# A change to a kernel

A Trainium2 kernel in raw Bass. Each change is traced through the code before it is run; then its result is given, and at the end why.

## The inputs

From the reference program:

~~~python
D_MODEL = 1024
BATCH = 1
SEQ = 256
DEPTH = 1
DEC_BATCH = 1
DEC_SEQ = 1024
PAST_LEN = 256
GRID_W = 64
N_HEADS = 8
HEAD_DIM = 64
V_DIM = 2 * HEAD_DIM
ATTN_WIDTH = N_HEADS * V_DIM
D_HYENA = D_MODEL // 2
HYENA_ORDER = 2
FILTER_EMB = 33
FILTER_HIDDEN = 64
D_FF = 4 * D_MODEL
ROPE_THETA = 10000.0
EPS = 1e-6
Q_BLOCK = 128
DECAY_TARGET = 1e-2
FAST_DECAY_PCT = 0.3
SLOW_DECAY_PCT = 1.5
Q_COLS = N_HEADS * 2 * HEAD_DIM
K_COLS = N_HEADS * 2 * HEAD_DIM
V_COLS = N_HEADS * V_DIM
HY_COLS = 3 * D_HYENA
GATE_COLS = 2 * D_MODEL
IN_COLS = Q_COLS + K_COLS + V_COLS + HY_COLS + GATE_COLS
SPLITS = (Q_COLS, Q_COLS + K_COLS, Q_COLS + K_COLS + V_COLS, Q_COLS + K_COLS + V_COLS + HY_COLS)
kernel_name = "diff_hyena_prefix_dit_step"
~~~

The reference program's inputs, by name, type and shape:

~~~text
x_prompt: float32 [1, 256, 1024]
x_sample: float32 [1, 1024, 1024]
cache_k: float32 [1, 1, 256, 8, 2, 64]
cache_v: float32 [1, 1, 256, 8, 128]
c: float32 [1, 1024]
c_ctx: float32 [1024]
w_ada: float32 [1, 1024, 6144]
b_ada: float32 [1, 6144]
norm1_g: float32 [1, 1024]
norm2_g: float32 [1, 1024]
w_in: float32 [1, 1024, 6656]
lam_q1: float32 [1, 64]
lam_k1: float32 [1, 64]
lam_q2: float32 [1, 64]
lam_k2: float32 [1, 64]
attn_subln_g: float32 [1, 128]
conv_w: float32 [1, 3, 1536]
conv_b: float32 [1, 1536]
filt_w1: float32 [1, 33, 64]
filt_b1: float32 [1, 64]
filt_w2: float32 [1, 64, 64]
filt_b2: float32 [1, 64]
filt_w3: float32 [1, 64, 2048]
filt_freq: float32 [1, 64]
hy_bias: float32 [1, 2, 512]
w_br_attn: float32 [1, 1024, 1024]
w_br_hy: float32 [1, 512, 1024]
w_out: float32 [1, 1024, 1024]
w_up: float32 [1, 1024, 4096]
w_down: float32 [1, 4096, 1024]
final_g: float32 [1024]
~~~

## The kernel

This version passes the check below. Parts that the changes do not touch are left out, as marked.

~~~python
from contextlib import ExitStack, contextmanager
import math
import numpy as np
import concourse.bass as bass
from concourse import mybir
F32 = mybir.dt.float32
F32R = mybir.dt.float32r
ALU = mybir.AluOpType
ACT = mybir.ActivationFunctionType
AX = mybir.AxisListType
P = 128
D = 1024
KD = D // P
CTX, LAT, PAST = 256, 1024, 256
# ... lines 15 to 21 left out
CH = 512
CHT = CH // P
# ... lines 24 to 33 left out
class Room:
    def __init__(self, nc, name, ctx):
        self.nc, self.name, self.ctx, self.sems, self.clears = nc, name, ctx, [], False
    def sb(self, name, shape, dt=F32):
        return self.ctx.enter_context(self.nc.sbuf_tensor(f"{self.name}_{name}", shape, dt))
    def bank(self, name):
# ... lines 40 to 44 left out
    def sem(self, name):
        self.sems.append(self.nc.alloc_semaphore(name=f"{self.name}_{name}"))
        return self.sems[-1]
# ... lines 48 to 59 left out
def products(pe, out, w_hi, w_lo, x_hi, x_lo, first, last, loose=False):
    pe.matmul(out, w_hi, x_hi, start=first, stop=False, skip_group_check=loose)
    pe.matmul(out, w_hi, x_lo, start=False, stop=False, skip_group_check=loose)
    return pe.matmul(out, w_lo, x_hi, start=False, stop=last, skip_group_check=loose)
def tiles(c):
    at, m = CHUNKS[c]
# ... lines 66 to 76 left out
def stage_heads(nc, g, h_hi, h_lo, ahead_at, ahead_hi, ahead_lo):
# ... lines 78 to 85 left out
    with stage(nc, "hd") as st:
        st.clears = True
# ... lines 88 to 114 left out
        bank = [st.bank(f"b{i}") for i in range(8)]
# ... lines 116 to 197 left out
        def _(act):
# ... lines 199 to 217 left out
            for n in range(N_QK):
# ... lines 219 to 224 left out
                for c, (at, m) in enumerate(CHUNKS):
                    to = at + PAST if n % 2 and c else at
# ... lines 227 to 267 left out
        def _(pe):
# ... lines 269 to 283 left out
            for n in range(NB):
                for group in value_groups(n):
                    pe.wait_ge(evac, o + len(group) - 8)
                    for kq in range(QUARTERS):
                        if group[0] == 0:
                            pe.wait_ge(lo_done, N_QK + n * QUARTERS + kq + 1 - AHEAD)
                        for x, t in enumerate(group):
                            tok = slice(t * P, (t + 1) * P)
# ... lines 292 to 343 left out
def unit_keys(u):
    return (0, CTX) if u % UNITS < CTX_Q else (CTX, PAST + LAT)
def key_chunks(n):
    return [(at, min(512, n - at)) for at in range(0, n, 512)]
def block_groups(u):
    nb = unit_keys(u)[1] // P
    return [(at, min(TBLOCKS, nb - at)) for at in range(0, nb, TBLOCKS)]
# ... lines 351 to 356 stand in the diff
    FIRST_OUTS = NC
    STEPS = ALL_UNITS + 2
    AHEAD = 2
    HY_V_AT = (HEADS - 1) * UNITS + 1
    assert OUTS == FIRST_OUTS + ALL_UNITS + 1
# ... lines 362 to 370 stand in the diff
        def in_turns(name, n):
            spare_at.append(st.place())
            return [st.sb(f"{name}{s}", [P, n], F32R) for s in range(2)]
# ... lines 374 to 376 left out
        st.sb("first", [P, 4 * KD * P])
# ... lines 378 to 403 left out
        def _(sp):
# ... lines 405 to 419 left out
            for u in range(STEPS):
# ... lines 421 to 438 left out
                if u >= 2 and r in (UNITS // 2 - 1, UNITS - 1):
                    half = r // (UNITS // 2)
# ... lines 441 to 471 left out
        def _(pe):
# ... lines 473 to 489 left out
            def qk_maps(u):
                h, col = u // UNITS, u % UNITS * P
# ... lines 492 to 545 left out
        def _(act):
# ... lines 547 to 551 left out
            def evacuate(x):
# ... lines 553 to 562 left out
                for skip, size, shift in parts:
                    to = at + skip + shift
# ... lines 565 to 619 left out
        def _(dve):
# ... lines 621 to 640 left out
            def weigh_left(n):
                dve.wait_ge(middle, n + 1)
                for col, to, m in AT:
                    ins = dve.scalar_tensor_tensor(out=conv[:, to], in0=pad[n % 2][:, col - 1:col - 1 + m],
                                                   scalar=cw[:, n, 0:1], in1=conv[:, to], op0=ALU.mult, op1=ALU.add)
                ins.then_inc(left, 1)
            def weigh_right(n):
                dve.wait_ge(left, n + 1)
                for col, to, m in AT:
                    ins = dve.scalar_tensor_tensor(out=conv[:, to], in0=pad[n % 2][:, col + 1:col + 1 + m],
# ... lines 651 to 678 left out
LAT_FT, CTX_FT = LAT // P, CTX // P
FTILES = LAT_FT + CTX_FT
HALF_T = [LAT // 2 // P, CTX // 2 // P]
HT = sum(HALF_T)
KU = 4
TAB_SLOTS = 5
SPEC = 3
# ... lines 686 to 692 stand in the diff
PI_F = 3.1415925
def even_tile(j):
    return j < LAT_FT // 2 if j < LAT_FT else j - LAT_FT < CTX_FT // 2
def partner(j):
    return j + 1 if j < LAT_FT // 2 else j + LAT_FT // 4
def filter_units():
    ctx = [(LAT_FT + j, c) for j in range(CTX_FT) for c in range(2)]
    low = [j for j in range(LAT_FT) if j % 2 == 0 and j < LAT_FT // 2 or LAT_FT // 2 <= j < 3 * LAT_FT // 4]
    odd, even = ([j for j in low if even_tile(j) == e] for e in (False, True))
# ... lines 702 to 717 left out
def stage_head(nc, g, h_hi, h_lo, h_at):
# ... lines 719 to 728 left out
    H = HALF_T[0]
# ... lines 730 to 738 left out
    with stage(nc, "fd") as st:
        x_at = st.place()
        x_hi, x_lo = (st.sb(f"x{n}", [P, NL, CH], F32R) for n in ("hi", "lo"))
        xc_hi, xc_lo = (st.sb(f"xc{n}", [P, NX, CH], F32R) for n in ("hi", "lo"))
        tab = [st.sb(f"tab{s}", [P, 2, KU, P], F32R) for s in range(TAB_SLOTS)]
# ... lines 744 to 748 left out
        row, half = 4 * T, 4 * CH
        at = h_at
# ... lines 751 to 771 left out
        at = x_at + 4 * NL * CH
# ... lines 773 to 776 left out
        wf = st.sb("wf", [P, 2 * FTILES])
        raw, sg = st.sb("cond", [P, KD, 2]), st.sb("sg", [P, KD, 2])
        lam_s, lam_x = st.sb("lams", [P, 2]), st.sb("lamx", [P, 2])
# ... lines 780 to 785 stand in the diff
        pm = mod_bank[:, 0:FIRST_ADA * 2].rearrange("p (u s) -> p u s", s=2)
        p_ada = mod_bank[:, ADA_N:2 * ADA_N]
        lam_bank = p_ada
        p_sum = bank[2][:, 0:SUM_N]
        (net_in, cond_in, w3_in, late_in, decay_c, decay_l, cleared, made_const, sig, done, lam_mm, lam_e, fb_done, net_mm,
         net_pre, net_y, net_h, w3_sum, w3_h, w3_l, f_h, f_l) = (st.sem(x) for x in (
            "net_in", "cond_in", "w3_in", "late_in", "decay_c", "decay_l", "cleared", "made_const", "sig", "done", "lam_mm",
            "lam_e", "fb_done", "net_mm", "net_pre", "net_y", "net_h", "w3_sum", "w3_h", "w3_l", "f_h", "f_l"))
        (taps, mixed, made, split_hi, spec_mm, scaled, crossed, step_done, ada_mm, ada_row, ada_turn, mod_done, a_done,
         nothing) = (st.sem(x) for x in (
            "taps", "mixed", "made", "split_hi", "spec_mm", "scaled", "crossed", "step_done", "ada_mm", "ada_row",
            "ada_turn", "mod_done", "a_done", "nothing"))
        (squared, token_sums, var_done, std_done, rstd_done, spread, r_done, xa_done, shifted, h_h, h_l) = (
            st.sem(x) for x in ("squared", "token_sums", "var_done", "std_done", "rstd_done", "spread", "r_done", "xa_done",
                                "shifted", "h_h", "h_l"))
        low0 = [st.sem(f"low0_{p}") for p in range(PAIRS)]
        low1_ctx, low1_odd, low1_even = (st.sem(f"low1_{n}") for n in ("ctx", "odd", "even"))
        stream_in = [st.sem(f"stream_in{s}") for s in range(STREAM)]
        ada_in = [st.sem(f"ada_in{s}") for s in range(2)]
        row_in = [st.sem(f"row_in{k}") for k in range(KD)]
# ... lines 806 to 811 stand in the diff
        w_hi, w_lo = ([st.over(f"w{x}{j}", w_at[j] + i * 4 * KD * P, [P, KD, P], F32R) for j in range(2)]
                      for i, x in enumerate(("hi", "lo")))
        block = st.block()
# ... lines 815 to 834 left out
        def time_tile(p, i):
            return 2 * (p - 1 if p else PAIRS - 1) + i
# ... lines 837 to 888 left out
        def _(sp):
# ... lines 890 to 907 left out
            for dst, src in ((emb, g.d["emb"]), (w1, g.d["filt_w1"]), (vec, g.d["filt_vec"]), (w2, g.d["filt_w2"])):
                sp.dma_start(dst[:], src).then_inc(net_in, 16)
# ... lines 910 to 915 stand in the diff
            load_ada(1)
            load_x(0)
# ... lines 918 to 965 left out
        def _(pool):
            def load_table(m):
                used = slice(0, len(operands(m % M)))
                pool.dma_start(tab[m % TAB_SLOTS][:, :, used], g.d["filt_tab"][m % M][:, :, used]
                               ).then_inc(tab_in[m % TAB_SLOTS], 16)
# ... lines 971 to 1016 left out
        def _(pe):
# ... lines 1018 to 1031 left out
            def token_sum(k):
                pe.wait_ge(squared, k + 1)
                x = stream[k % STREAM]
                for q in range(STRIPS):
# ... lines 1036 to 1041 stand in the diff
                    pe.wait_ge(mixed, s)
                if o == 0:
                    pe.wait_ge(f_l, 1 + (p + 1) // 2)
                else:
                    pe.wait_ge(w3_l, 2)
                for i in range(2):
                    tile = slice(time_tile(p, i) * P, (time_tile(p, i) + 1) * P)
                    for f, w, start, stop in ((f_hi, w3_hi, True, False), (f_hi, w3_lo, False, False),
# ... lines 1050 to 1055 stand in the diff
            def layer(n, i):
                at, m = NET_CH[i]
                w, x = (w1[:], emb) if n == 0 else (w2[:], h[0:HID])
                if n:
                    pe.wait_ge(net_h, i + 1)
                pe.matmul(bank[i][:, 0:m], w, x[:, at:at + m], start=True, stop=True).then_inc(net_mm, 1)
            def unit(m):
                o, u = m // M, m % M
                pe.wait_ge(tab_in[m % TAB_SLOTS], 16 * (m // TAB_SLOTS + 1))
                t_hi, t_lo = (tab[m % TAB_SLOTS][:, i] for i in range(2))
# ... lines 1066 to 1151 left out
        def _(act):
# ... lines 1153 to 1157 left out
            def sine(n, i):
# ... lines 1159 to 1193 left out
            def shift(k):
                act.wait_ge(xa_done, k + 1)
                dst = x_row[k] if k in POOL_LOWS else h_hi[:, k]
                for s, (at, m) in enumerate(SEGS):
                    ins = act.activation(dst[:, at:at + m], x_row[k][:, at:at + m], ACT.Identity,
                                         bias=g.mod[:, k, s:s + 1])
# ... lines 1200 to 1298 left out
        def _(dve):
            steps = [0]
            def step(ins):
                ins.then_inc(step_done, 1)
                steps[0] += 1
                dve.wait_ge(step_done, steps[0])
# ... lines 1305 to 1327 left out
            def pair(s):
# ... lines 1329 to 1338 left out
                for i in range(2):
                    for d in range(2):
                        ins = dve.tensor_tensor(dst[:, 2 * d + i], tap_bank[2 * i + d][:], decay[:, time_tile(p, i)], ALU.mult)
                ins.then_inc(mixed, 1)
                dve.wait_ge(mixed, s + 1)
                if lat:
# ... lines 1345 to 1352 left out
                    for i in range(2):
                        dve.tensor_tensor(out[:, 2 * i], t[:, 2 * i], t[:, 2 * i + 1], ALU.add)
                        ins = dve.tensor_tensor(out[:, 2 * i + 1], t[:, 2 * i], t[:, 2 * i + 1], ALU.subtract)
# ... lines 1356 to 1367 left out
            def modulations():
                for s in range(2):
                    ins = dve.tensor_tensor(g.mod[:, 0:FIRST_ADA, s], pm[:, :, s], g.bada[:, 0:FIRST_ADA], ALU.add)
# ... lines 1371 to 1373 left out
                for s in range(2):
                    ins = dve.scalar_tensor_tensor(out=a[:, :, s], in0=g.mod[:, KD:2 * KD, s], scalar=1.0, in1=g.n1[:],
# ... lines 1376 to 1391 left out
            def multiply(k):
                dve.wait_ge(row_in[k], 16)
                for s, (at, m) in enumerate(SEGS):
                    x = x_row[k][:, at:at + m]
                    ins = dve.scalar_tensor_tensor(out=x, in0=x, scalar=a[:, k, s:s + 1], in1=acc[:, at:at + m],
                                                   op0=ALU.mult, op1=ALU.mult)
                ins.then_inc(xa_done, 1)
            def lower(k):
                dve.wait_ge(h_h, k + 1)
                for s, (at, m) in enumerate(SEGS):
                    ins = dve.scalar_tensor_tensor(out=h_lo[:, k, at:at + m], in0=x_row[k][:, at:at + m],
# ... lines 1403 to 1472 left out
            cross(M + ODD_UNITS + 4)
            lower(6)
# ... lines 1475 to 1491 stand in the diff
    if u < FWD_U - 1:
        n = u + 1
    elif u == FWD_U - 1:
        n = FWD_RUNS
    elif u < NU - 1:
        n = FWD_RUNS + u - FWD_U + 1
    else:
        n = RUNS
    return o * RUNS + n
ON_Z = HEADS // 2
# ... lines 1502 to 1507 stand in the diff
    with stage(nc, "hy") as st:
        early_at = st.place()
        e_hi, e_lo, o_hi, o_lo = (st.sb(x, [P, HT, CH], F32R) for x in ("ehi", "elo", "ohi", "olo"))
        x2 = st.over("x2", early_at, [P, CHT, T])
        o_first = st.over("o0", early_at + 4 * CHT * T, [P, ON_Z * UNITS, VD])
        assert early_at + 4 * CHT * T + 4 * ON_Z * UNITS * VD <= st.place()
        p_sb = [st.sb(f"p{s}", [P, CH]) for s in range(2)]
        g_from = st.place()
        gc_hi, gc_lo, gs_hi, gs_lo = (st.sb(x, [P, FTILES, CH], F32R) for x in ("gchi", "gclo", "gshi", "gslo"))
        assert all(g_from <= at and at + 4 * T <= st.place() for at in v_at)
        v = [st.over(f"v{c}", at, [P, T]) for c, at in enumerate(v_at)]
        tab = [st.sb(f"tab{s}", [P, 2, KU, P], F32R) for s in range(TAB_SLOTS)]
        spec_at = st.place()
        spec = [st.sb(f"spec{s}", [P, SPEC - s, CH]) for s in range(2)]
# ... lines 1522 to 1534 stand in the diff
        def spectra(j):
            return SPEC if j in (0, LAT_FT) else 2
        def forward_banks(n):
            pair = FWD_PAIR[n // FTILES][n % FTILES]
            return bank[2 * pair], bank[2 * pair + 1]
        @block.sync
        def _(sp):
            def load_spec(n):
                o, j = divmod(n, FTILES)
                if n >= 2:
                    sp.wait_ge(fwd_read, n - 1)
                sp.dma_start(spec[n % 2][:, 0:spectra(j)], g.spec[o, j, :, 0:spectra(j), :]
                             ).then_inc(spec_in[n % 2], 16)
            sp.wait_ge(tab_in[2 * TOGETHER - 1], 16)
            for n in range(2):
# ... lines 1550 to 1556 stand in the diff
            for c in range(2):
                sp.dma_start(x1[c][:], g.convT[CHT + c]).then_inc(x1_in, 16)
            sp.wait_ge(x1_turned, HT)
            for n in range(FTILES, 2 * FTILES):
                load_spec(n)
            sp.wait_ge(runs, RUNS + FWD_RUNS)
            sp.dma_start(x2[:], g.convT[2 * CHT:].rearrange("c p t -> p c t")).then_inc(early_in, 16)
            for h in range(ON_Z):
                sp.dma_start(o_first[:, h * UNITS:(h + 1) * UNITS], g.o[h]).then_inc(early_in, 16)
            sp.wait_ge(early_in, 16 * (1 + ON_Z))
        @block.tensor
        def _(pe):
            def turn_v(n):
                mirror, tile = JOBS[n]
# ... lines 1571 to 1576 left out
            def turn_x1(tile):
                if tile == 0:
                    pe.wait_ge(x1_in, 16 * CHT)
                    pe.wait_ge(fwd_read, FTILES)
                else:
                    pe.wait_ge(zdone, tile)
                for mirror in range(2):
                    for c in range(CHT):
                        mm = pe.transpose(bank[mirror][:, c * P:(c + 1) * P], x1[c][:, stored_columns(mirror, tile)],
                                          g.ident[:])
                mm.then_inc(x1_turned, 1)
            def banks_free(o, j):
                pairs = FWD_PAIR[o]
                if pairs[j] in pairs[:j]:
                    last = max(x for x in range(j) if pairs[x] == pairs[j])
                    pe.wait_ge(fwd_read, o * FTILES + last + 1)
                elif o == 0 and pairs[j] >= 2:
                    pe.wait_ge(z_moved, len(JOBS))
# ... lines 1595 to 1601 stand in the diff
                hi, lo = (e_hi, e_lo) if even_tile(j) == (c == 0) else (o_hi, o_lo)
                unit, at = (2 * j + c, 0) if j < LAT_FT else (FWD_U - 1, 2 * (j - LAT_FT) + c - HALF_T[0])
                m = o * NU + unit
                first = 0 if j < LAT_FT else HALF_T[0]
                pe.wait_ge(tab_in[m % TAB_SLOTS], 16 * (m // TAB_SLOTS + 1))
                t_hi, t_lo = (tab[m % TAB_SLOTS][:, h] for h in range(2))
                for tile in tiles:
                    mm = products(pe, forward_banks(o * FTILES + j)[c][:], t_hi[:, at + tile], t_lo[:, at + tile],
# ... lines 1610 to 1615 stand in the diff
                for j in range(TOGETHER):
                    banks_free(o, j)
                for tile in range(HALF_T[0]):
                    pe.wait_ge(fold_lo, o * HT + tile + 1)
# ... lines 1620 to 1627 left out
                for j in range(TOGETHER, FTILES):
                    banks_free(o, j)
                    if j == LAT_FT:
                        pe.wait_ge(fold_lo, o * HT + HT)
                    tiles = range(HALF_T[0]) if j < LAT_FT else range(HALF_T[0], HT)
# ... lines 1633 to 1665 stand in the diff
                for mirror in range(2):
                    n = 2 * i + mirror
                    act.wait_ge(v_turned, n + 1)
                    act.activation(z[mirror][:, i], bank[4 + n % 4][:], ACT.Copy).then_inc(z_moved, 1)
            def split_fold(n):
                act.wait_ge(folded, n + 1)
                act.activation(e_hi[:, n % HT], scr[n % 2][:, 0], ACT.Copy).then_inc(fold_hi, 1)
                act.activation(o_hi[:, n % HT], scr[n % 2][:, 1], ACT.Copy).then_inc(fold_hi, 1)
            def split_product(n):
                j = n % FTILES
                act.wait_ge(g_ready, n + 1)
                act.activation(gc_hi[:, j], scr[n % 2][:, 0], ACT.Copy).then_inc(g_hi, 1)
                act.activation(gs_hi[:, j], scr[n % 2][:, 2], ACT.Copy).then_inc(g_hi, 1)
# ... lines 1679 to 1683 left out
            for o in range(2):
                for j in range(FTILES):
                    split_product(o * FTILES + j)
                for i in range(HT):
# ... lines 1688 to 1697 stand in the diff
        def _(pool):
            def load_table(m):
                if m < 2 * NU:
                    if m >= TAB_SLOTS:
                        pool.wait_ge(runs, runs_after_unit(m - TAB_SLOTS))
                    pool.dma_start(tab[m % TAB_SLOTS][:], g.d["hy_tab"][m % NU]).then_inc(tab_in[m % TAB_SLOTS], 16)
            def sine_low(n):
# ... lines 1705 to 1720 stand in the diff
                for j in range(FTILES):
                    for u in range(2 * j, min(2 * j + 2, FWD_U)):
                        load_table(o * NU + u + TAB_SLOTS)
                    if j:
                        sine_low(o * FTILES + j - 1)
# ... lines 1726 to 1750 stand in the diff
                if n >= 2:
                    dve.wait_ge(fold_lo, n - 1)
                i = n % HT
                dve.tensor_tensor(scr[n % 2][:, 0], z[0][:, i], z[1][:, i], ALU.add)
                dve.tensor_tensor(scr[n % 2][:, 1], z[0][:, i], z[1][:, i], ALU.subtract).then_inc(folded, 1)
            def fold_low(n):
                dve.wait_ge(fold_hi, 2 * n + 2)
# ... lines 1758 to 1763 stand in the diff
                dve.tensor_tensor(gc_lo[:, j], scr[n % 2][:, 0], gc_hi[:, j], ALU.subtract).then_inc(g_lo, 1)
            for i in range(HT):
                fold(i)
# ... lines 1767 to 1769 left out
            for o in range(2):
                for j in range(FTILES):
# ... lines 1772 to 1778 left out
                    if n >= 2:
                        dve.wait_ge(g_lo, n - 1)
                        dve.wait_ge(gs_low, n - 1)
# ... lines 1782 to 1784 left out
                    dve.tensor_tensor(w[:, 3], c[:], sp_[:, 1], ALU.mult).then_inc(fwd_read, 1)
                    dve.wait_ge(fwd_read, n + 1)
                    dve.tensor_tensor(w[:, 0], w[:, 0], w[:, 1], ALU.subtract)
                    dve.tensor_tensor(w[:, 2], w[:, 2], w[:, 3], ALU.add).then_inc(g_ready, 1)
                    if j:
# ... lines 1790 to 1818 stand in the diff
def stage_merge(nc, g, z, z_at, l0_all, ss_all, early_at, x2, o_first):
    K = HEADS + CHT
    N = HEADS * UNITS
    JOBS = [(m, tile) for tile in range(HT) for m in range(2)]
# ... lines 1823 to 1829 left out
    with stage(nc, "mg") as st:
        st.clears = True
# ... lines 1832 to 1853 left out
        bank = [[st.bank(f"{x}{c}") for c in range(NC)] for x in "ah"]
# ... lines 1855 to 1861 left out
        hi_done, lo_done, sig, mm, gated, summed = (
            st.sem(x) for x in ("hi_done", "lo_done", "sig", "mm", "gated", "summed"))
# ... lines 1864 to 1978 left out
        def _(pe):
# ... lines 1980 to 1994 left out
            def part(n, k, c):
# ... lines 1996 to 2032 left out
        def _(dve):
# ... lines 2034 to 2075 left out
            for n in range(KD):
                dve.wait_ge(sig, n + 1)
                for c, (at, m) in enumerate(CHUNKS):
                    dve.wait_ge(mm, n * NC + c + 1)
                    for h in range(2):
                        part = gate[n % 2][:, h, at:at + m]
# ... lines 2082 to 2102 left out
def up_products():
    begun = [(0, i, g) for i in (1, 2) for g in range(2)]
    first = [(0, i, 0) for i in (5, 6, 3, 7, 4)]
# ... lines 2106 to 2109 left out
    last = [(PAIRS_UP - 1, i, g) for i in (1, 2, 5, 3, 6, 7, 4) for g in range(2)]
# ... lines 2111 to 2113 left out
def down_jobs():
    jobs = []
    for i in range(GROUPS):
        last = i == GROUPS - 1
# ... lines 2118 to 2122 left out
def stage_tail(nc, g, from_at, m_row, rows_to, next_at, next_raw, next_hi, next_lo):
# ... lines 2124 to 2138 left out
    with stage(nc, "tl") as st:
# ... lines 2140 to 2181 left out
        g_hi, g_lo = ([st.over(f"g{x}{s}", slot_at[s + 1] + i * 4 * KD * P, [P, 2, HK, P], F32R) for s in range(3)]
# ... lines 2183 to 2195 left out
        bank = [st.bank(f"b{i}") for i in range(8)]
# ... lines 2197 to 2204 left out
        x_in, hi_done, lo_done, m_h, m_l, mm, added, sq_done, summed, sums, var_done, std_done, rstd_done, diag_done = (
            st.sem(x) for x in ("x_in", "hi_done", "lo_done", "m_h", "m_l", "mm", "added", "sq_done", "summed", "sums",
                                "var_done", "std_done", "rstd_done", "diag_done"))
# ... lines 2208 to 2745 left out
        def _(dve):
# ... lines 2747 to 2798 left out
            def first_lower(p, h):
                hi, lo, _ = f["b21" if h else "b11", p]
                dve.wait_ge(first_h, 2 * p + h + 1)
                dve.tensor_tensor(lo, x1[:, HK * h:HK * h + HK, quad(p)], hi, ALU.subtract).then_inc(first_l, 1)
            def late_lower(name, p):
                hi, lo, src = f[name, p]
# ... lines 2805 to 3005 left out
def build(nc, d, scratch="Internal"):
# ... lines 3007 to 3021 left out
    with stage(nc, "all") as st:
        g.ident = st.sb("ident", [P, P])
# ... lines 3024 to 3030 left out
        with stage(nc, "h") as hs:
            h_at = hs.place()
            h_hi = hs.sb("hi", [P, KD, T], F32R)
            h_lo = hs.sb("lo", [P, KD, T], F32R)
            ahead = stage_head(nc, g, h_hi, h_lo, h_at)
            first = stage_heads(nc, g, h_hi, h_lo, *ahead)
# ... lines 3037 to 3051 left out
    return np.ascontiguousarray(np.stack([u, d], axis=1)).reshape(-1, P, KD, P)
# ... lines 3053 to 3059 left out
    both = np.concatenate(ang, axis=0)
# ... lines 3061 to 3071 left out
    return np.concatenate([f for both in zip(low, high) for f in both])
# ... lines 3073 to 3082 left out
def two_parts(a):
    a = np.ascontiguousarray(a, dtype=np.float32)
    hi = rounded(a)
    return np.ascontiguousarray(np.stack([hi, rounded(a - hi)], axis=2))
def twice(a, axis):
    return np.ascontiguousarray(np.concatenate([a, a], axis=axis))
# ... lines 3089 to 3091 left out
def filter_tables():
    out = []
    for j, c in filter_units():
        L, jj = (LAT, j) if j < LAT_FT else (CTX, j - LAT_FT)
# ... lines 3096 to 3110 left out
def hyena_tables():
    def cs(L, times, freqs, sine):
        ang = math.pi * (times[:, None] + 0.5) * freqs[None, :] / L
        a = np.sin(ang) if sine else np.cos(ang)
        if sine and freqs[0] == 0:
# ... lines 3116 to 3127 stand in the diff
    return np.stack(out).astype(np.float32)
def filter_rows():
    embs, decays = [], []
    bands = (EMB - 1) // 2
    deltas = np.linspace(math.log(1e-2) / 0.3, math.log(1e-2) / 1.5, CH, dtype=np.float32).astype(np.float64)
    for L in (LAT, CTX):
# ... lines 3134 to 3148 left out
def lay_out(i):
# ... lines 3150 to 3152 left out
    a = {
# ... lines 3154 to 3164 left out
        "cache_v": np.ascontiguousarray(i["cache_v"][0, 0].reshape(PAST // P, P, HEADS, VD).transpose(2, 1, 0, 3)),
        "lam": np.concatenate([i["lam_q1"], i["lam_q2"], i["lam_k1"], i["lam_k2"]], axis=1),
        "w_br": units(np.concatenate([i["w_br_hy"][0], i["w_br_attn"][0]], axis=0)),
        "w_tail": np.concatenate([units(i["w_out"][0]), mlp_units(i["w_up"][0], i["w_down"][0])]),
        **filter_rows(), "filt_tab": two_parts(filter_tables()), "hy_tab": two_parts(hyena_tables()),
# ... lines 3170 to 3176 stand in the diff
        "w_v": np.ascontiguousarray(w_in[:, k_end:v_end].reshape(QUARTERS, 2, P, NB, 512).transpose(3, 0, 2, 1, 4)
                                    .reshape(NB * QUARTERS, P, KD, P)),
    }
    return a
_OUTS = {"y": (KD, P, T), "new_k": (HEADS, P, CTX), "new_v": (CTX // P, P, D)}
# ... lines 3182 to 3198 left out
~~~

## The check

Each version is built for the chip and then run in the instruction-level simulator with its race detector on. The run must end, and the outputs must be finite and agree with the reference within bounds. A version can fail by a data race, a semaphore race, a deadlock, NaN or inf, wrong values, a read of memory that it has not written, or a refusal by the build. The simulator fills memory that was never written with NaN and refuses most reads of bytes that still belong to an earlier tile.

## Change 1, to the kernel above

~~~diff
--- before.py
+++ after.py
@@ -351,6 +351,7 @@
 GROUPS_BEFORE = [0]
 for _u in range(ALL_UNITS):
     GROUPS_BEFORE.append(GROUPS_BEFORE[-1] + len(block_groups(_u)))
+FOURTH = LAT // 4
 def stage_attention(nc, g, h_hi, h_lo, w_hi, w_lo, l0_all, ss_all):
     N = U_U + G_U
     OUTS = N * NC
@@ -362,9 +363,12 @@
     PAD = T + 3
     THIRDS = [(0, 432), (432, 424), (856, 424)]
     AT = []
-    for col, tok, m in ((1, 0, CTX), (CTX + 2, CTX, LAT)):
-        AT.append((col, slice(tok, tok + m // 2), m // 2))
-        AT.append((col + m // 2, slice(tok + m - 1, tok + m // 2 - 1, -1), m // 2))
+    AT.append((1, slice(0, CTX // 2), CTX // 2))
+    AT.append((1 + CTX // 2, slice(CTX - 1, CTX // 2 - 1, -1), CTX // 2))
+    for part, to in enumerate((slice(CTX, CTX + FOURTH), slice(CTX + 2 * FOURTH - 1, CTX + FOURTH - 1, -1),
+                               slice(CTX + 3 * FOURTH, CTX + 4 * FOURTH),
+                               slice(CTX + 3 * FOURTH - 1, CTX + 2 * FOURTH - 1, -1))):
+        AT.append((CTX + 2 + part * FOURTH, to, FOURTH))
     with stage(nc, "at") as st:
         first_at = st.place()
         spare_at = []
@@ -686,7 +690,7 @@
 FILT_LAT_U, FILT_CTX_U = 2 * LAT_FT + 1, 2 * CTX_FT + 1
 N_FILT_U = FILT_LAT_U + FILT_CTX_U
 FWD_U = 2 * LAT_FT + 1
-INV_U = 4 * HALF_T[0] + 1
+INV_U = 3 * HALF_T[0] + 1
 TWO_PI_HI = 6.28125
 TWO_PI_LO = 2 * math.pi - TWO_PI_HI
 ROUND = 1.5 * 2.0 ** 23
@@ -780,6 +784,7 @@
         r = st.sb("r", [P, SUM_N])
         turn = st.sb("turn", [P, 2])
         a = st.sb("a", [P, KD, 2])
+        hy_bias = st.sb("hybias", [P, 2, CHT])
         tap_bank = [st.bank(f"tap{i}") for i in range(4)]
         bank = [st.bank(f"b{i}") for i in range(NB)]
         mod_bank = st.bank("mod")
@@ -806,6 +811,7 @@
         tab_in = [st.sem(f"tab_in{s}") for s in range(TAB_SLOTS)]
         stored = [st.sem(f"stored{s}") for s in range(OB)]
         w_in, w_split, w_low = st.sem("w_in"), st.sem("w_split"), st.sem("w_low")
+        bias_in = st.sem("bias_in")
         slot = H * half
         w_raw = [st.over(f"wraw{j}", x_at + (NL + H) * half + 4 * KD * P * j, [P, KD, P]) for j in range(2)]
         w_at = [x_at + slot, x_at + 2 * slot]
@@ -910,6 +916,7 @@
             for dst, src in ((raw, g.d["cond"]), (lam, g.d["lam"])):
                 sp.dma_start(dst[:], src).then_inc(cond_in, 16)
             sp.dma_start(w3_raw[:], g.d["filt_w3"]).then_inc(w3_in, 16)
+            sp.dma_start(hy_bias[:], g.d["hy_bias"]).then_inc(bias_in, 16)
             ctx_tiles, lat_tiles = slice(2 * H, 2 * HT), slice(0, 2 * H)
             sp.dma_start(decay[:, ctx_tiles], g.d["decay"][:, ctx_tiles]).then_inc(decay_c, 16)
             load_ada(0)
@@ -1036,6 +1043,11 @@
                     mm = pe.matmul(p_sum[32 * q:32 * q + 32], g.ones[:, 0:32], x[:, q * SUM_N:(q + 1) * SUM_N],
                                    start=(k == 0), stop=(k == KD - 1))
                 mm.then_inc(token_sums, 1)
+            def at_zero(o):
+                pe.wait_ge(bias_in, 16)
+                for c in range(CHT):
+                    pe.matmul(tap_bank[0][0:1, c * P:(c + 1) * P], hy_bias[:, o, c:c + 1], g.ident[:], start=False,
+                              stop=False)
             def taps_of(s):
                 o, p = PAIR_ORDER[s]
                 if s:
@@ -1050,6 +1062,8 @@
                                               (f_lo, w3_hi, False, True)):
                         for d in range(2):
                             rows_ = slice(HID * d, HID * d + HID)
+                            if time_tile(p, i) in (0, 2 * H) and d == 0 and stop:
+                                at_zero(o)
                             mm = pe.matmul(tap_bank[2 * i + d][:], f[rows_, tile], w[rows_, o], start=start, stop=stop)
                             if i == 1 and stop:
                                 mm.then_inc(taps, 1)
@@ -1475,17 +1489,28 @@
             lower(7)
     return w_at, w_hi, w_lo
 def stored_columns(mirror, tile):
-    first, L, tile = (CTX, LAT, tile) if tile < HALF_T[0] else (0, CTX, tile - HALF_T[0])
-    first += mirror * (L // 2)
-    return slice(first + tile * P, first + (tile + 1) * P)
+    if tile < HALF_T[0]:
+        at = CTX + mirror * (LAT // 2) + tile % 2 * FOURTH + tile // 2 * P
+    else:
+        at = mirror * (CTX // 2) + (tile - HALF_T[0]) * P
+    return slice(at, at + P)
 def folded_columns(mirror, tile):
-    if not mirror:
-        return stored_columns(mirror, tile)
-    first, L, tile = (CTX, LAT, tile) if tile < HALF_T[0] else (0, CTX, tile - HALF_T[0])
-    last = first + L - 1 - tile * P
-    return slice(last, last - P if last >= P else None, -1)
+    if tile >= HALF_T[0]:
+        at = (tile - HALF_T[0]) * P
+        if not mirror:
+            return slice(at, at + P)
+        last = CTX - 1 - at
+        return slice(last, last - P if last >= P else None, -1)
+    first = LAT // 2 - 1 - tile // 2 * P if tile % 2 else tile // 2 * P
+    if mirror:
+        first = LAT - 1 - first
+    first += CTX
+    return slice(first, first + P) if tile % 2 == mirror else slice(first, first - P, -1)
+def folded_times():
+    return np.concatenate([np.arange(LAT // 2 - 1 - i // 2 * P, LAT // 2 - 1 - i // 2 * P - P, -1) if i % 2
+                           else np.arange(i // 2 * P, i // 2 * P + P) for i in range(HALF_T[0])]).astype(np.float64)
 FWD_RUNS = 2 * FTILES
-RUNS = FWD_RUNS + 4 * HT
+RUNS = FWD_RUNS + 3 * HALF_T[0] + 4
 NU = FWD_U + INV_U
 def runs_after_unit(m):
     o, u = divmod(m, NU)
@@ -1502,6 +1527,10 @@
 PARTS = [(0, 0), (1, 1), (0, 1), (1, 0)]
 FWD_PAIR = [[0, 1, 2, 3, 0, 1, 2, 3, 0, 1], [1, 3, 2, 0, 1, 3, 2, 0, 1, 2]]
 TOGETHER = 2
+EVEN_BANKS = [[(4, 5, 6, 7), (6, 7, 2, 3)], [(6, 7, 0, 1), (6, 7, 0, 1)]]
+ODD_BANKS = [[(2, 3), (4, 5), (4, 5), (6, 7), (4, 5)], [(2, 3), (4, 5), (2, 3), (4, 5), (6, 7)]]
+def runs_before(i):
+    return 3 * i + i % 2
 def stage_hyena(nc, g, z, v_at):
     JOBS = [(mirror, tile) for tile in range(HT) for mirror in range(2)]
     LAT_JOBS = 2 * HALF_T[0]
@@ -1522,13 +1551,14 @@
         x1 = [st.over(f"x1{c}", spec_at + c * 4 * T, [P, T]) for c in range(2)] + [
             st.sb(f"x1{c}", [P, T]) for c in range(2, CHT)]
         scr = [st.sb(f"scr{s}", [P, 4, CH]) for s in range(2)]
-        bias = st.sb("bias_b", [P, 2, CH])
+        q_sb = st.sb("q", [P, 2, CH])
+        sums = [scr[0][:, 2], scr[0][:, 3], scr[1][:, 2], scr[1][:, 3]]
         bank = [st.bank(f"b{i}") for i in range(8)]
-        names = ("bias_in", "runs", "folded", "fold_hi", "fold_lo", "fwd_read", "g_ready", "g_hi", "g_lo", "biased",
-                 "p_copied", "q_read", "zdone", "step", "v_turned", "z_moved", "x1_in", "x1_turned", "early_in",
+        names = ("runs", "folded", "fold_hi", "fold_lo", "fwd_read", "g_ready", "g_hi", "g_lo", "p_copied",
+                 "even_read", "butterflied", "q_read", "zdone", "v_turned", "z_moved", "x1_in", "x1_turned", "early_in",
                  "gs_low")
-        (bias_in, runs, folded, fold_hi, fold_lo, fwd_read, g_ready, g_hi, g_lo, biased, p_copied, q_read, zdone,
-         step_sem, v_turned, z_moved, x1_in, x1_turned, early_in, gs_low) = (st.sem(x) for x in names)
+        (runs, folded, fold_hi, fold_lo, fwd_read, g_ready, g_hi, g_lo, p_copied, even_read, butterflied, q_read,
+         zdone, v_turned, z_moved, x1_in, x1_turned, early_in, gs_low) = (st.sem(x) for x in names)
         tab_in = [st.sem(f"tab_in{s}") for s in range(TAB_SLOTS)]
         spec_in = [st.sem(f"spec_in{s}") for s in range(2)]
         block = st.block()
@@ -1550,7 +1580,6 @@
                 load_spec(n)
             for c in range(2, CHT):
                 sp.dma_start(x1[c][:], g.convT[CHT + c]).then_inc(x1_in, 16)
-            sp.dma_start(bias[:], g.d["hy_bias"]).then_inc(bias_in, 16)
             for n in range(2, FTILES):
                 load_spec(n)
             sp.wait_ge(fwd_read, FTILES)
@@ -1595,7 +1624,7 @@
                 elif o and pairs[j] == 0:
                     pe.wait_ge(zdone, HT)
                 elif o and pairs[j] == 1:
-                    pe.wait_ge(fwd_read, FTILES)
+                    pe.wait_ge(even_read, 2)
                 elif o:
                     pe.wait_ge(q_read, HT if pairs[j] == 2 else HT - 1)
             def forward(o, j, c, tiles, last):
@@ -1610,6 +1639,54 @@
                                   hi[:, tile], lo[:, tile], tile == first, tile == last)
                 if tiles[-1] == last:
                     mm.then_inc(runs, 1)
+            def even_free(o, pair):
+                if pair == 0:
+                    pe.wait_ge(fwd_read, o * FTILES + LAT_FT)
+                    return
+                pe.wait_ge(even_read, 2 * o + 1)
+                if o == 0:
+                    pe.wait_ge(q_read, 1)
+            def odd_free(o, i):
+                if i == 0:
+                    pe.wait_ge(fwd_read, (o + 1) * FTILES - o)
+                elif i == 1 and o == 0:
+                    pe.wait_ge(even_read, 1)
+                elif i == 1:
+                    pe.wait_ge(fwd_read, 2 * FTILES)
+                elif i == 2 and o == 0:
+                    pe.wait_ge(q_read, 2)
+                elif i == 3 and o == 0:
+                    pe.wait_ge(even_read, 2)
+                elif i == 4 and o == 1:
+                    pe.wait_ge(even_read, 4)
+                else:
+                    pe.wait_ge(q_read, o * HT + i - 1)
+            def inverse(o, i, x):
+                q, half = PARTS[x]
+                odd = half ^ q
+                hi, lo = (gs_hi, gs_lo) if half else (gc_hi, gc_lo)
+                b_p, b_q = (bank[b] for b in ODD_BANKS[o][i])
+                if i == HALF_T[0]:
+                    unit, at, n_runs = NU - 1, x, [(b_q if q else b_p, [LAT_FT + odd], x < 2, x >= 2)]
+                else:
+                    unit, at = FWD_U + runs_before(i) + x - 2 * (i % 2), 0
+                    from_ = LAT_FT // 2 * odd
+                    if odd:
+                        n_runs = [(b_q if q else b_p, range(from_, from_ + 4), True, True)]
+                    else:
+                        pair = EVEN_BANKS[o][i // 2][2 * q:2 * q + 2]
+                        n_runs = [(bank[pair[k]], range(2 * k, 2 * k + 2), True, True) for k in range(2)]
+                m = o * NU + unit
+                pe.wait_ge(tab_in[m % TAB_SLOTS], 16 * (m // TAB_SLOTS + 1))
+                t_hi, t_lo = (tab[m % TAB_SLOTS][:, h] for h in range(2))
+                for out, g_tiles, first, last in n_runs:
+                    for tile in g_tiles:
+                        if i == 0 or i == HALF_T[0]:
+                            pe.wait_ge(gs_low if half else g_lo, o * FTILES + tile + 1)
+                        mm = products(pe, out[:], t_hi[:, at], t_lo[:, at], hi[:, tile], lo[:, tile],
+                                      first and tile == g_tiles[0], last and tile == g_tiles[-1])
+                        at += 1
+                mm.then_inc(runs, 1)
             for n in range(LAT_JOBS):
                 turn_v(n)
             for o in range(2):
@@ -1633,33 +1710,20 @@
                     for c in range(2):
                         forward(o, j, c, tiles, tiles[-1])
                 for i in range(HT):
-                    n = o * HT + i
-                    if i < 2:
-                        pair = 2 + n % 2
-                        last = max(x for x in range(FTILES) if FWD_PAIR[o][x] == pair)
-                        pe.wait_ge(fwd_read, o * FTILES + last + 1)
-                    else:
-                        pe.wait_ge(q_read, n - 1)
-                    for x, (q, half) in enumerate(PARTS):
-                        hi, lo = (gs_hi, gs_lo) if half else (gc_hi, gc_lo)
-                        odd = half ^ q
-                        if i < HALF_T[0]:
-                            unit, at = FWD_U + 4 * i + x, 0
-                            tiles = range(LAT_FT // 2 * odd, LAT_FT // 2 * (odd + 1))
-                        else:
-                            unit, at, tiles = NU - 1, x, range(LAT_FT + odd, LAT_FT + odd + 1)
-                        m = o * NU + unit
-                        pe.wait_ge(tab_in[m % TAB_SLOTS], 16 * (m // TAB_SLOTS + 1))
-                        t_hi, t_lo = (tab[m % TAB_SLOTS][:, h] for h in range(2))
-                        for k, tile in enumerate(tiles):
-                            if i == 0 or i == HALF_T[0]:
-                                pe.wait_ge(gs_low if half else g_lo, o * FTILES + tile + 1)
-                            mm = products(pe, bank[4 + 2 * (n % 2) + q][:], t_hi[:, at + k], t_lo[:, at + k],
-                                          hi[:, tile], lo[:, tile], x < 2 and k == 0,
-                                          x >= 2 and k == len(tiles) - 1)
-                        mm.then_inc(runs, 1)
-                        if o == 0 and i and x == 1:
+                    if i < HALF_T[0] and i % 2 == 0:
+                        even_free(o, i // 2)
+                        inverse(o, i, 0)
+                        if o == 0 and i:
                             turn_x1(i - 1)
+                        inverse(o, i, 1)
+                    odd_free(o, i)
+                    if i == HALF_T[0]:
+                        inverse(o, i, 0)
+                        inverse(o, i, 1)
+                    inverse(o, i, 2)
+                    if o == 0 and i in (1, 3, HALF_T[0]):
+                        turn_x1(i - 1)
+                    inverse(o, i, 3)
         @block.scalar
         def _(act):
             def move_z(i):
@@ -1688,10 +1752,20 @@
                     n = o * HT + i
                     if o == 0 and i:
                         split_fold(HT + i - 1)
-                    act.wait_ge(runs, o * RUNS + FWD_RUNS + 4 * i + 3)
-                    if n >= 2:
-                        act.wait_ge(q_read, n - 1)
-                    act.activation(p_sb[n % 2][:], bank[4 + 2 * (n % 2)][:], ACT.Copy).then_inc(p_copied, 1)
+                    if i == HALF_T[0]:
+                        act.wait_ge(runs, o * RUNS + FWD_RUNS + runs_before(i) + 3)
+                        act.wait_ge(even_read, 2 * o + 2)
+                        act.activation(p_sb[0][:], bank[ODD_BANKS[o][i][0]][:], ACT.Copy).then_inc(p_copied, 1)
+                    elif i % 2 == 0:
+                        pair = o * 2 + i // 2
+                        if pair:
+                            act.wait_ge(even_read, pair)
+                        if o and i == 0:
+                            act.wait_ge(q_read, HT)
+                        for k in range(2):
+                            act.wait_ge(runs, o * RUNS + FWD_RUNS + runs_before(i) + k + 1)
+                            act.activation(p_sb[k][:], bank[EVEN_BANKS[o][i // 2][1 + k]][:], ACT.Copy
+                                           ).then_inc(p_copied, 1)
                 if o == 0:
                     split_fold(2 * HT - 1)
         @block.gpsimd
@@ -1705,16 +1779,6 @@
                 j = n % FTILES
                 pool.wait_ge(g_hi, 2 * n + 2)
                 pool.tensor_tensor(gs_lo[:, j], scr[n % 2][:, 2], gs_hi[:, j], ALU.subtract).then_inc(gs_low, 1)
-            def biased_tile(n):
-                o, i = divmod(n, HT)
-                if i >= 2:
-                    pool.wait_ge(zdone, n - 1)
-                else:
-                    pool.wait_ge(g_lo, (o + 1) * FTILES)
-                    pool.wait_ge(gs_low, (o + 1) * FTILES)
-                for h in range(2):
-                    m = pool.tensor_tensor(scr[n % 2][:, 2 + h], z[h][:, i], bias[:, o], ALU.mult)
-                m.then_inc(biased, 1)
             for m in range(TAB_SLOTS):
                 load_table(m)
             for o in range(2):
@@ -1726,25 +1790,10 @@
                 for u in range(FWD_U, FWD_U + 2):
                     load_table(o * NU + u + TAB_SLOTS)
                 sine_low((o + 1) * FTILES - 1)
-                load_table(o * NU + FWD_U + 2 + TAB_SLOTS)
-                if o == 0:
-                    pool.wait_ge(bias_in, 16)
-                biased_tile(o * HT)
-                load_table(o * NU + FWD_U + 3 + TAB_SLOTS)
-                biased_tile(o * HT + 1)
-                for u in range(FWD_U + 4, FWD_U + 8):
+                for u in range(FWD_U + 2, NU):
                     load_table(o * NU + u + TAB_SLOTS)
-                for i in range(2, HT):
-                    biased_tile(o * HT + i)
-                    for u in range(FWD_U + 4 * i, min(FWD_U + 4 * i + 4, NU)):
-                        load_table(o * NU + u + TAB_SLOTS)
         @block.vector
         def _(dve):
-            n_steps = [0]
-            def step(ins):
-                ins.then_inc(step_sem, 1)
-                n_steps[0] += 1
-                dve.wait_ge(step_sem, n_steps[0])
             def fold(n):
                 if n < HT:
                     dve.wait_ge(z_moved, 2 * n + 2)
@@ -1758,6 +1807,35 @@
                 dve.tensor_tensor(e_lo[:, n % HT], scr[n % 2][:, 0], e_hi[:, n % HT], ALU.subtract)
                 dve.tensor_tensor(o_lo[:, n % HT], scr[n % 2][:, 1], o_hi[:, n % HT], ALU.subtract
                                    ).then_inc(fold_lo, 1)
+            def even_sums(o, pair):
+                if pair == 0:
+                    dve.wait_ge(gs_low, (o + 1) * FTILES)
+                else:
+                    dve.wait_ge(butterflied, HALF_T[0] * o + 2)
+                a_c, _, _, b_s = (bank[b] for b in EVEN_BANKS[o][pair])
+                dve.wait_ge(runs, o * RUNS + FWD_RUNS + runs_before(2 * pair) + 2)
+                for k, read in enumerate((a_c, b_s)):
+                    dve.wait_ge(p_copied, 5 * o + 2 * pair + k + 1)
+                    dve.tensor_tensor(sums[2 * k], read[:], p_sb[k][:], ALU.add)
+                    ins = dve.tensor_tensor(sums[2 * k + 1], read[:], p_sb[k][:], ALU.subtract)
+                ins.then_inc(even_read, 1)
+                dve.wait_ge(even_read, 2 * o + pair + 1)
+            def odd_tile(o, i):
+                n = o * HT + i
+                b_p, b_q = (bank[b] for b in ODD_BANKS[o][i])
+                if i == HALF_T[0]:
+                    dve.wait_ge(runs, (o + 1) * RUNS)
+                    dve.wait_ge(p_copied, 5 * o + 5)
+                    dve.tensor_tensor(z[0][:, i], p_sb[0][:], b_q[:], ALU.add)
+                    dve.tensor_tensor(z[1][:, i], p_sb[0][:], b_q[:], ALU.subtract).then_inc(q_read, 1)
+                    return
+                dve.wait_ge(runs, o * RUNS + FWD_RUNS + runs_before(i + 1))
+                q = q_sb[:, i % 2]
+                dve.tensor_tensor(z[0][:, i], b_p[:], sums[i % 2], ALU.add)
+                dve.tensor_tensor(q, b_q[:], sums[2 + i % 2], ALU.add).then_inc(q_read, 1)
+                dve.wait_ge(q_read, n + 1)
+                dve.tensor_tensor(z[1][:, i], z[0][:, i], q, ALU.subtract)
+                dve.tensor_tensor(z[0][:, i], z[0][:, i], q, ALU.add).then_inc(butterflied, 1)
             def product_low(n):
                 j = n % FTILES
                 dve.wait_ge(g_hi, 2 * n + 2)
@@ -1790,29 +1868,25 @@
                         product_low(n - 1)
                 product_low((o + 1) * FTILES - 1)
                 for i in range(HT):
-                    n = o * HT + i
                     if o == 0 and i:
                         fold_low(HT + i - 1)
-                    q = bank[4 + 2 * (n % 2) + 1]
-                    dve.wait_ge(runs, o * RUNS + FWD_RUNS + 4 * i + 4)
-                    dve.wait_ge(p_copied, n + 1)
-                    dve.wait_ge(biased, n + 1)
-                    dve.tensor_tensor(z[0][:, i], p_sb[n % 2][:], q[:], ALU.add)
-                    dve.tensor_tensor(z[1][:, i], p_sb[n % 2][:], q[:], ALU.subtract).then_inc(q_read, 1)
-                    dve.wait_ge(q_read, n + 1)
-                    for h in range(2):
-                        a = dve.tensor_tensor(z[h][:, i], z[h][:, i], scr[n % 2][:, 2 + h], ALU.add)
+                    if i < HALF_T[0] and i % 2 == 0:
+                        even_sums(o, i // 2)
+                    odd_tile(o, i)
                     if o == 0:
-                        step(a)
+                        dve.wait_ge(q_read, i + 1)
                         dve.wait_ge(x1_turned, i + 1)
+                        if i < HALF_T[0]:
+                            dve.wait_ge(butterflied, i + 1)
                         for h in range(2):
                             a = dve.tensor_tensor(z[h][:, i], z[h][:, i], bank[h][:], ALU.mult)
-                    a.then_inc(zdone, 1)
-                    dve.wait_ge(zdone, n + 1)
-                    if o == 0:
+                        a.then_inc(zdone, 1)
+                        dve.wait_ge(zdone, i + 1)
                         fold(HT + i)
                 if o == 0:
                     fold_low(2 * HT - 1)
+            dve.wait_ge(butterflied, 2 * HALF_T[0])
+            dve.wait_ge(q_read, 2 * HT)
     return early_at, x2, o_first
 GATE1, SHIFT2, SCALE2, GATE2 = (n * KD for n in (2, 3, 4, 5))
 SEG_OF = [0, 1, 1]
@@ -3116,12 +3190,12 @@
             a[:, 0] = np.sin(math.pi * (times + 0.5))
         return a
     fl, fc = frequencies(LAT).astype(np.float64), frequencies(CTX).astype(np.float64)
-    tl, tc = np.arange(LAT // 2, dtype=np.float64), np.arange(CTX // 2, dtype=np.float64)
+    tl, tc = folded_times(), np.arange(CTX // 2, dtype=np.float64)
     out = [table_tiles(cs(LAT, tl, fl[j * P:(j + 1) * P], c)) for j in range(LAT_FT) for c in range(2)]
     out.append(np.stack([cs(CTX, tc, fc[j * P:(j + 1) * P], c) for j in range(CTX_FT) for c in range(2)], axis=1))
     half = LAT // 2
     for i in range(HALF_T[0]):
-        for q, sine in PARTS:
+        for q, sine in PARTS[2 * (i % 2):]:
             odd = sine ^ q
             out.append(table_tiles(cs(LAT, tl[i * P:(i + 1) * P], fl[half * odd:half * (odd + 1)], sine).T))
     out.append(np.stack([cs(CTX, tc, fc[P * (s ^ q):P * (s ^ q) + P], s).T for q, s in PARTS], axis=1))
@@ -3170,7 +3244,7 @@
         "filt_w1": twice(i["filt_w1"][0], 1), "filt_w2": twice(i["filt_w2"][0], 1),
         "filt_vec": twice(np.stack([i["filt_b1"][0], i["filt_b2"][0], i["filt_freq"][0]], axis=1), 0),
         "filt_w3": twice(i["filt_w3"][0].reshape(HID, 2, 2, CH), 0),
-        "hy_bias": np.ascontiguousarray(np.broadcast_to(i["hy_bias"][0], (P, 2, CH))),
+        "hy_bias": np.ascontiguousarray(i["hy_bias"][0].reshape(2, CHT, P).transpose(2, 0, 1)),
         "conv": np.ascontiguousarray(np.stack([*i["conv_w"][0], i["conv_b"][0]]).reshape(4, 3 * CHT, P)
                                      .transpose(2, 1, 0)),
         "subln": np.ascontiguousarray(i["attn_subln_g"].reshape(P, 1)),
~~~

### Trace

1. The diff in order.
 - `FOURTH`, `AT`: the latent part of `conv` is stored as four runs of 256 columns.
 - `INV_U` goes from 17 to 13, so `NU` = 30.
 - Head stage: `hy_bias` [P,2,4], `bias_in`, one DMA, and `at_zero`, which adds matmuls into `tap_bank[0]` row 0.
 - `stored_columns`, `folded_columns` and `folded_times`: the new time order. `RUNS` = 20+12+4 = 36.
 - `EVEN_BANKS`, `ODD_BANKS`, `runs_before`: PSUM banks and run counts of the inverse.
 - Hyena stage: `bias` becomes `q_sb`. `sums` lie on `scr[..][:, 2:4]`. `even_read` and `butterflied` arrive; `biased` and `step` go.
 - PE, ACT, Pool and DVE inverse loops rewritten; host tables and the `hy_bias` layout changed.

2. Column order. `AT` part 1 sends tokens 256..511 to `slice(CTX+511, CTX+255, -1)`, so column CTX+256+k holds token 511-k. Part 2 puts token 512+k at CTX+768+k, and part 3 puts token 1023-k at CTX+512+k. `stored_columns(0,1)` starts at CTX+256, tokens 511..384; `(1,1)` starts at CTX+768, tokens 512..639, the mirrors. Tile 3 gives 383..256. `folded_times` gives 0..127, 511..384, 128..255, 383..256. `folded_columns(0,1)` is `slice(CTX+511, CTX+383, -1)` and `(1,1)` ascends from CTX+512. All three agree.

3. Units and runs. `runs_before` gives 0, 4, 6, 10, 12. The unit formula gives 17..20, 21..22, 23..26, 27..28, then NU-1 = 29. The host appends `PARTS[2 * (i % 2):]`, that is 4, 2, 4, 2 units and one context unit: 13. `runs_after_unit(17)` = 21, the first inverse run. The counts match.

4. The butterfly algebra. For even f, cos at 511-t is cos(πf/2) times cos at t, and the sine takes the opposite sign. Thus f%4==0 must fill tiles 0,1 and f%4==2 tiles 2,3. `sums[1]` = a_c - p_sb[0], and `sums[3]` = b_s - sin class 0, which has the right signs. The special row sin(π(t+.5)) at f=0 flips sign under 511-t, like class 0. Do tiles 0,1 really hold one class? `partner(j)` returns j+1 for j<4, and f and 1024-f have the same class mod 4; `zip(low, high)` interleaves accordingly. The lines that choose `low` are left out, so the class split itself is consistent with the print but not shown.

5. PSUM banks, o=0. Even pair 0 uses 4..7, whose last forwards are j=6,7; `fwd_read` ≥ 8 covers them. Odd tile 0 uses 2,3 (j=9): `fwd_read` 10. Tile 1 on 4,5: `even_read` 1. Pair 1 on 6,7,2,3: `even_read` 1 and `q_read` 1. Tile 2 on 4,5: `q_read` 2. Tile 3 on 6,7: `even_read` 2. Tile 4 on 4,5: `q_read` 3. `turn_x1` keeps banks 0,1 with `zdone`.

6. PSUM banks, o=1. Forward pair 1 (banks 2,3) was last read by `even_sums(0,1)`, hence `even_read` 2; pair 3 waits `q_read` 4, and pair 2 waits `q_read` 5. Inverse pair 0 on 6,7,0,1: `fwd_read` 18 covers j=5 and 7. Tile 0 on 2,3 (j=8): `fwd_read` 19. Tile 1 on 4,5 (j=9): 20. Tiles 2, 3 wait `q_read` 6, 7; tile 4 on 6,7 waits `even_read` 4. ACT reads idx 1 and 2 while DVE reads idx 0 and 3. The page on PSUM in the Trainium skill makes same-bank access by two engines an error; these are distinct banks, and DVE takes one PSUM input per instruction.

7. SBUF reuse. Can `sums` overwrite `scr[:,2]` while Pool reads it? `dve.wait_ge(gs_low, (o + 1) * FTILES)` stands first, and `gs_low` follows `g_hi`, so ACT is done too. Pair 1 waits `butterflied` 4o+2. `fold` uses only slices 0 and 1. `p_sb` is rewritten after `even_read`, and for o=1 after `q_read` HT, which follows the last context read. `z[0]`, written by DVE, is read back only after `q_read` n+1, as the VectorE page's stale-read warning demands; `sums` are read after `even_read`. For o=0 the multiply waits `butterflied` i+1, and the context tile `q_read`. The removed `zdone` of o=1 is replaced by the two final waits.

8. Does a cycle arise? `turn_x1(0)` comes at i=1 after run 25, which needs `even_read` 1 only. DVE then forms `zdone` 1, and `turn_x1(1)` at i=2 waits exactly that. `turn_x1(2)` at i=3 waits `zdone` 2; `turn_x1(3)` at i=4 waits `zdone` 3. ACT at i=4 first runs `split_fold(8)`, which needs DVE's i=3, which needs `turn_x1(3)`, issued before run x=3. Pool waits for runs 21 and 22 before `sine_low(9)`; those runs need only g tiles 0..3, so `gs_low` 10 follows. `turn_x1(4)` is in left-out lines, as its predecessor must be. No cycle shows.

9. Tables: Pool's `range(FWD_U + 2, NU)` ends at m = 34, and o=1 resumes at 35. Context accumulates x=0 then x=2 in b_p, x=1 then x=3 in b_q, with start on x<2; ACT reads b_p after run 35 while PE writes the other bank.

10. `at_zero`. `time_tile(p, i)` equals 0 or 8 only with i=0, and d is 0, so the open bank is `tap_bank[0]`. Its first product had start=True and the last comes after, so start=False adds in row 0; M=1, K=128, N=128 float32 is legal. `bias_in` 16 covers the one DMA. The host array is (128,2,4), matching the tile. A unit tap at lag 0 reproduces bias times z if `decay` at 0 is 1; that formula is left out. Who orders `g.ident` before this read is also in left-out lines, and the rules on partial outputs in an open group are left open.

11. Space: `hybias` adds 32 bytes per partition; `q` has the shape of the removed `bias`. Semaphores: one added in `fd`, three removed and two added in `hy`.

12. Weighing: no printed line fails. The riskiest new access is `sums` on `scr`, closed by the `gs_low` wait, with bank reuse closed in steps 5 and 6. What remains open is the frequency class split and the lag-zero decay, where a fault would give wrong values. A pass is the forecast.

Verdict before the run: it passes the check (chance of passing: 77 in 100).

### Result

The version passed the check. It also gave the right result on a Trainium2 chip.

## Why change 1 passed

A near version failed with a data race:

~~~text
PsumBankConflict: PSUM bank conflict (core 0): PE WRITE(hy_b4) and the earlier DVE READ(hy_b4) both use PSUM bank 4, partitions 0-31, and nothing orders them: the earlier instruction is DVE instruction #1040 and engine PE is only synchronized with DVE instructions through #1035.
Prior Instruction I-14596 : DVE TensorTensor wait:S[hy_runs]>=26 out=[dt.float32@z_F_set+512:[[2560, 128], [1, 512]]] in=[dt.float32@hy_b4_set:[[512, 128], [1, 512]], dt.float32@hy_scr0_set+1536:[[2048, 128], [1, 512]]] op=AluOpType.add 
[cut]
~~~

From that version to this one:

~~~diff
--- before.py
+++ after.py
@@ -1654,4 +1654,6 @@
                 elif i == 1:
                     pe.wait_ge(fwd_read, 2 * FTILES)
+                elif i == 2 and o == 0:
+                    pe.wait_ge(q_read, 2)
                 elif i == 3 and o == 0:
                     pe.wait_ge(even_read, 2)
@@ -1884,4 +1886,6 @@
                 if o == 0:
                     fold_low(2 * HT - 1)
+            dve.wait_ge(butterflied, 2 * HALF_T[0])
+            dve.wait_ge(q_read, 2 * HT)
     return early_at, x2, o_first
 GATE1, SHIFT2, SCALE2, GATE2 = (n * KD for n in (2, 3, 4, 5))
~~~

The easiest place to break is the reuse of banks 4 and 5. `ODD_BANKS[0]` gives (4, 5) to tiles 1, 2 and 4, so tile 2 overwrites the banks of the tile just before it, while the general branch `pe.wait_ge(q_read, o * HT + i - 1)` covers only the tile two back. `odd_free` therefore needs its own line: `elif i == 2 and o == 0: pe.wait_ge(q_read, 2)`.

The near version lacked it and fell to the general branch, `q_read` 1. The message shows the result: DVE #1040 waits `hy_runs` 26 (20 + 6), writes `z` at column 512 and reads `hy_b4`, so it is tile 1's first add. PE was ordered only through #1035. Counting back by the code, the add and the subtract of `fold` and the two subtractions of `fold_low` lie between, so #1035 is the multiply that raises `zdone` to 1, which `turn_x1(1)` awaits. The part of the message shown prints in full only the DVE instruction; by the code the PE write to `hy_b4` is tile 2's matmul, since tile 4, the only later user of bank 4 in this pass, first waits `q_read` 3.

The old loop alternated `4 + 2 * (n % 2)`, so `q_read` n - 1 was enough there. The rule comes from the message and the Trainium skill's PSUM page: two engines on one bank and quadrant must be ordered. The other reuses recount correctly. The near version on the chip: not run.

The trace in hindsight. The forecast was right. Step 5 decided it with "Tile 2 on 4,5: `q_read` 2", the very wait whose absence gave the conflict; its other waits and those of step 6 recount correctly. Step 4 rested on left-out lines for the mod-4 class split, and step 10 for `decay` at lag zero and the readiness of `g.ident`; step 10 also left open adding into part of an open group. Step 8 rested on left-out lines for `turn_x1(4)`. The pass and the right result on the chip settle those doubts for this kernel's inputs.

To carry over. When a change replaces strictly alternating PSUM banks by a table, find for every entry the last reader of each bank and check that the wait reaches that reader; a general "two tiles back" wait fails where adjacent tiles share a bank.
